# A change to a kernel

A Trainium2 kernel in Tile for eight cores. Each change is traced through the code before it is run; then its result is given, and at the end why.

## The inputs

From the reference program:

~~~python
D_MODEL = 1024
BATCH = 1
SEQ = 256
DEPTH = 2
N_MIXERS = 2
HEAD_DIM = 64
N_HEADS = D_MODEL // HEAD_DIM
ATTN_WIDTH = N_HEADS * HEAD_DIM
ROPE_THETA = 10000.0
NORM_EPS = 1e-6
NSA_KV_HEADS = 2
NSA_GROUP = N_HEADS // NSA_KV_HEADS
NSA_KV_WIDTH = NSA_KV_HEADS * HEAD_DIM
NSA_BRANCHES = 3
CMP_LEN = 32
CMP_STRIDE = 16
CMP_HIDDEN = 256
SLC_LEN = 64
SLC_TOP = 16
WIN_LEN = 512
NSA_IN = ATTN_WIDTH + 6 * NSA_KV_WIDTH + ATTN_WIDTH + NSA_BRANCHES * N_HEADS
SLC_Q_BLOCK = 32
WIN_Q_BLOCK = 128
DIL_PATTERNS = ((128, 1), (512, 4), (2048, 16))
DIL_GROUP_HEADS = (N_HEADS - 2 * (N_HEADS // 3), N_HEADS // 3, N_HEADS // 3)
DIL_IN = 4 * ATTN_WIDTH
DIL_Q_BLOCK = 32
kernel_name = "hybrid_nsa_dilated_adaln_trunk"
_drawn_inputs = setup_float32
def setup_float32(seed: int = 0) -> dict:
    key = jax.random.key(0)
    ks = jax.random.split(key, 16)
    n_a = len(range(0, DEPTH, N_MIXERS))
    n_b = len(range(1, DEPTH, N_MIXERS))
    D = D_MODEL
    def nrm(k, shape, s):
        return jax.random.normal(k, shape, jnp.float32) * s
    return {
        "x": nrm(ks[0], (BATCH, SEQ, D), 1.0),
        "c": nrm(ks[1], (BATCH, D), 1.0),
        "norm_g": 1.0 + nrm(ks[2], (DEPTH, D), 0.05),
        "ada_w": nrm(ks[3], (DEPTH, D, 3 * D), 0.5 * D ** -0.5),
        "ada_b": nrm(ks[4], (DEPTH, 3 * D), 0.02),
        "nsa_w_in": nrm(ks[5], (n_a, D, NSA_IN), D ** -0.5),
        "nsa_pe_k": nrm(ks[6], (n_a, CMP_LEN, HEAD_DIM), 0.1),
        "nsa_pe_v": nrm(ks[7], (n_a, CMP_LEN, HEAD_DIM), 0.1),
        "nsa_ck_w1": nrm(ks[8], (n_a, CMP_LEN * HEAD_DIM, CMP_HIDDEN), (CMP_LEN * HEAD_DIM) ** -0.5),
        "nsa_ck_w2": nrm(ks[9], (n_a, CMP_HIDDEN, HEAD_DIM), CMP_HIDDEN ** -0.5),
        "nsa_cv_w1": nrm(ks[10], (n_a, CMP_LEN * HEAD_DIM, CMP_HIDDEN), (CMP_LEN * HEAD_DIM) ** -0.5),
        "nsa_cv_w2": nrm(ks[11], (n_a, CMP_HIDDEN, HEAD_DIM), CMP_HIDDEN ** -0.5),
        "nsa_w_out": nrm(ks[12], (n_a, ATTN_WIDTH, D), ATTN_WIDTH ** -0.5),
        "dil_w_in": nrm(ks[13], (n_b, D, DIL_IN), D ** -0.5),
        "dil_w_out": nrm(ks[14], (n_b, ATTN_WIDTH, D), ATTN_WIDTH ** -0.5),
        "final_g": 1.0 + nrm(ks[15], (D,), 0.05),
    }
def setup_float32(seed=0):
    import zlib
    import numpy as np
    out = dict(_drawn_inputs(seed))
    spreads = {}
    factors = {'norm_g': 5.12,
     'ada_b': 4.402,
     'nsa_pe_k': 8.0,
     'nsa_pe_v': 8.0,
     'nsa_ck_w1': 4.085,
     'nsa_ck_w2': 4.026}
    for name, (base, spread) in spreads.items():
        noise = np.random.default_rng([zlib.crc32(name.encode()), seed]).standard_normal(out[name].shape)
        drawn = base * np.exp(spread * noise) if base else spread * noise
        out[name] = jnp.asarray(drawn.astype(out[name].dtype))
    for name, factor in factors.items():
        out[name] = (out[name] * factor).astype(out[name].dtype)
    return out
def setup_inputs():
    return {k: jnp.asarray(v).astype(jnp.bfloat16) for k, v in setup_float32(0).items()}
~~~

## The kernel

This version passes the check below. Parts that the changes do not touch are left out, as marked.

~~~python
import numpy as np
import ml_dtypes
import concourse.bass as bass
from concourse import mybir
BF = mybir.dt.bfloat16
FH = mybir.dt.float16
F32 = mybir.dt.float32
FR = mybir.dt.float32r
ACT = mybir.ActivationFunctionType
ALU = mybir.AluOpType
AX = mybir.AxisListType
GROUPS = [list(range(8))]
BIG = -1.0e30
ALL8 = ("core_a", "core_b", "hbm")
IN4 = ("core_b", "hbm")
def input_shard_spec():
    return {
        "ada_w": (None, None, ALL8),
        "ada_b": (None, ALL8),
        "nsa_ck_w1": (None, IN4, None),
        "nsa_cv_w1": (None, IN4, None),
        "nsa_pe_k": (None, IN4, None),
        "nsa_pe_v": (None, IN4, None),
    }
def _bf(a):
    return np.ascontiguousarray(np.asarray(a, np.float32).astype(ml_dtypes.bfloat16))
# ... lines 27 to 84 left out
def kernel(tc, ins, outs):
    nc = tc.nc
    V, S, P, T, SP = nc.vector, nc.scalar, nc.gpsimd, nc.tensor, nc.sync
    dr = {k: nc.inline_tensor(v, name="c_" + k) for k, v in _consts().items()}
    with tc.sbuf_pool(name="sb", bufs=1) as sb, tc.psum_pool(name="ps", bufs=8) as ps, tc.manual_schedule():
        def tl(name, shape, dt=F32):
            return sb.tile(shape, dt, name=name)
        def bank(name, shape, dt=F32):
            return ps.tile(shape, dt, name=name, tag="bank")
        def hold(dst, src):
            V.tensor_copy(dst, src)
        class Hub:
            pass
        hub = Hub()
        def open_hub(outs_):
            hub.outs = outs_
            hub.cm = tc.collective(replica_groups=GROUPS, shared_outs=outs_, sems=len(outs_))
            hub.cc = hub.cm.__enter__()
            hub.n = 0
        def send(dst, src, **kw):
            k = hub.n
            hub.n += 1
            inc = hub.cc.remote_dma_broadcast_einops(dst, src, remote_sem=hub.cc.sems[k], **kw)
            return k, inc, dst
        def recv(tok):
            k, inc, dst = tok
            hub.cc.wait_inc(hub.cc.sems[k], inc, acquire=[dst])
        AGP = dict(repeat="R p f -> S p R f")
        A2A = dict(rearrange="R p S f -> S p R f")
        def mm(out, lhsT, rhs, start, stop, **kw):
            T.matmul(out, lhsT, rhs, start=start, stop=stop, skip_group_check=True, **kw)
# ... lines 116 to 120 left out
        ada = tl("ada", [128, 2, 8, 384], BF)
# ... lines 122 to 124 left out
        wq = tl("wq", [128, 8, 128], BF)
        wv = tl("wv", [128, 8, 262], BF)
# ... lines 127 to 135 left out
        wo0 = tl("wo0", [128, 8, 128], BF)
# ... lines 137 to 139 left out
        wd = tl("wd", [128, 8, 4, 128], BF)
        for t in range(2):
            SP.dma_start(out=x_sb[:, t, :], in_=ins["x"][0, 128 * t:128 * t + 128, :])
        S.dma_start(out=rowc[:], in_=ins["c"][0].rearrange("(c p) -> c p", p=128))
        S.dma_start(out=bfc[:, 0:128], in_=dr["bfc"][:, 0:128])
        def load_ada(l, h0, h1):
            for hh in range(h0, h1):
                SP.dma_start(out=ada[:, l, 2 * hh:2 * hh + 2, :],
                             in_=ins["ada_w"][l, 256 * hh:256 * hh + 256, :].rearrange("(c p) n -> p c n", p=128))
        def cols(off, n):
            return w_in[:, bass.ds(off, n)].rearrange("(c p) n -> p c n", p=128)
# ... lines 151 to 160 left out
        def loads_w1():
# ... lines 162 to 171 left out
            for i in range(2):
                SP.dma_start(out=wv[:, 4 * i:4 * i + 4, 134:262],
                             in_=cols(pid * 128 + 1792, 128)[:, 4 * i:4 * i + 4, :])
            for i in range(2):
                SP.dma_start(out=wv[:, :, 64 * i:64 * i + 64], in_=cols(g4 * 64 + (1024 + 384 + 256 * i), 64))
            SP.dma_start(out=wv[:, :, 128:134], in_=cols(pid * 6 + 2816, 6))
            for i in range(2):
                SP.dma_start(out=w2[:, :, i, :], in_=ins["nsa_ck_w2"][0].rearrange("(c p) d -> p c d", p=128))
            SP.dma_start(out=w2[:, :, 2, :], in_=ins["nsa_cv_w2"][0].rearrange("(c p) d -> p c d", p=128))
        wdl = ins["dil_w_in"][0].rearrange("(c p) (k n) -> p c k n", p=128, k=4)
        def load_wd(ids):
            for i in ids:
                for c in range(0, 8, 4):
                    SP.dma_start(out=wd[:, c:c + 4, i, :], in_=wdl[:, c:c + 4, i, bass.ds(pid * 128, 128)])
        def loads_w2():
            load_ada(1, 0, 4)
            wsrc = ins["nsa_w_out"][0].rearrange("(c p) n -> p c n", p=128)
            for i in range(2):
                SP.dma_start(out=wo0[:, 4 * i:4 * i + 4, :],
                             in_=wsrc[:, 4 * i:4 * i + 4, bass.ds(pid * 128, 128)])
            load_wd((1, 0))
        def loads_w3():
            load_wd((2, 3))
            SP.dma_start(out=corec[:], in_=dr["corec"][bass.ds(pid, 1), :, :].rearrange("a p n -> (a p) n"))
            SP.dma_start(out=selb[:], in_=dr["selb"][:, :].rearrange("p (a b) -> p a b", a=2))
            SP.dma_start(out=repj[:], in_=dr["repj"][:, 0:128])
            SP.dma_start(out=cn[:], in_=dr["repj"][:, 128:144])
            src = ins["dil_w_out"][0].rearrange("(c p) n -> p c n", p=128)
            for c in range(8):
                SP.dma_start(out=wo1[:, c, :], in_=src[:, c, :])
            for j in range(4):
                SP.dma_start(out=fgb[32 * j:32 * j + 32, :],
                             in_=ins["final_g"][256 * j:256 * j + 256].unsqueeze(0).to_broadcast([32, 256]))
        idb = bfc[:, 0:128]
        caus = bfc[:, 128:256]
        causT = bfc[:, 256:384]
        cs_sb = tl("cs_sb", [128, 512])
        cosT = cs_sb[:, 0:256]
        sinT = cs_sb[:, 256:512]
        cmpm = f32c[:].rearrange("p (a t n) -> p a t n", a=2, t=2)
        sel4 = smalls[:, 0:512].rearrange("p (a b) -> p a b", a=4)
        selm = smalls[:, 512:640]
        modall = [tl("mod0", [128, 8, 3]), tl("mod1", [128, 8, 3])]
        evp = tl("evp", [128, 8, 60])
        ozr = tl("ozr", [128, 2, 8, 128], FH)
        evh = tl("evh", [128, 2, 8, 128], BF)
        evl = tl("evl", [128, 8, 256], BF)
        evs = tl("evs", [128, 8, 2])
        xr = tl("xr", [128, 8, 32])
        ozr1 = tl("ozr1", [128, 8, 96], FH)
        evo = tl("evo", [128, 8, 256], BF)
        open_hub([modall[0][:], evp[:], modall[1][:], ozr[:, 0], ozr[:, 1], evh[:, 0], evh[:, 1], evs[:], evl[:],
                  xr[:], ozr1[:], evo[0:64], evo[64:128]])
        fz = tl("fz", [128, 512], BF)
        V.memset(fz[:], 0.0)
        nfill = [0]
        def fill(n):
            nfill[0] += 1
            f = bank("fill%d" % nfill[0], [128, 512])
            for _ in range(n):
                mm(f[:], fz[:, 0:128], fz[:], True, True)
        warm = tl("warm", [128, 2])
        V.memset(warm[:], 0.0)
        S.activation(warm[:, 1:2], warm[:, 0:1], ACT.Exp)
        pidS = S.partition_id()
        pidV = V.partition_id()
        pidT = T.partition_id()
# ... lines 239 to 246 left out
        vaug = tl("vaug", [128, 2, 2, 65], FH)
# ... lines 248 to 252 left out
        ones1 = tl("ones1", [128, 128])
# ... lines 254 to 267 left out
        idf = tl("idf", [128, 128])
        perm = tl("perm", [128, 128])
# ... lines 270 to 293 left out
        ms = tl("ms", [128, 2])
        V.tensor_scalar(ms[:], ss[:, 0:2], 1.0 / 1024.0, 1e-6, ALU.mult, ALU.add)
        V.scalar_tensor_tensor(sc[:, :, 1], sc32[:], 0.5, sc[:, :, 0], ALU.mult, ALU.subtract)
        rstd = tl("rstd", [128, 2])
# ... lines 298 to 303 left out
        A = [tl("A0", [128, 8]), tl("A1", [128, 8])]
        fl = [m[:].rearrange("p r j -> p (r j)") for m in modall]
        m3 = [tl("m30", [128, 3]), tl("m31", [128, 3])]
        def mod_mm(l):
            mp = bank("mp%d" % l, [128, 3, 2])
            for j in range(3):
                mm(mp[:, j, 0:1], rowb[:], idb[0:6, 3 * l + j:3 * l + j + 1], j == 0, False)
            for c in range(8):
                for j in range(3):
                    mm(mp[:, j, :], ada[:, l, c, 128 * j:128 * j + 128], sc[:, c, :], False, c == 7)
            return mp
        def mod_sum(l, mp):
            V.tensor_reduce(m3[l][:], mp[:], axis=AX.X, op=ALU.add)
        def mod_ag(l):
            recv(send(modall[l][:], m3[l][:], **AGP))
        def mod_a(l):
            V.scalar_tensor_tensor(A[l][:], fl[l][:, 8:16], 1.0, gT[:, l, :], ALU.add, ALU.mult)
# ... lines 321 to 337 left out
        hhi = tl("hhi", [128, 8, 256], FH)
        hf = tl("hf", [128, 8, 256], FR)
        wkcf = tl("wkcf", [128, 8, 128], FR)
        wksf = tl("wksf", [128, 8, 128], FR)
        wqf = tl("wqf", [128, 8, 128], FR)
# ... lines 343 to 347 left out
        for cc2 in range(4):
            xh = bank("xh%d" % cc2, [128, 2, 256])
            for c in (2 * cc2, 2 * cc2 + 1):
                for t in range(2):
                    for i in range(2):
                        mm(xh[:, c % 2, 128 * t:128 * t + 128], x_sb[:, t, 128 * c:128 * c + 128],
                           dg[:, t, i, :], (i == 0), (i == 1))
                xhs.append(xh[:, c % 2, :])
        cs_ps = bank("cs_ps", [128, 512])
        mm(cs_ps[:, 0:256], csc[:, 512:640], csc[:, 0:256], True, True)
        mm(cs_ps[:, 256:512], csc[:, 640:768], csc[:, 256:512], True, True)
        order = (0, 2, 1, 3, 4, 6, 5, 7)
        for c in order:
            if (c // 2) % 2:
                V.tensor_scalar(hf[:, c, :], xhs[c], A[0][:, c:c + 1], fl[0][:, c:c + 1], ALU.mult, ALU.add)
            else:
                S.activation(hf[:, c, :], xhs[c], ACT.Identity, bias=fl[0][:, c:c + 1], scale=A[0][:, c:c + 1])
        S.activation(cs_sb[:], cs_ps[:], ACT.Copy)
        for c in range(4):
            V.tensor_copy(hhi[:, c, :], hf[:, c, :])
        pkc = bank("pkc", [128, 256])
        pks = bank("pks", [128, 256])
        pq = bank("pq", [128, 256])
        def proj(o, w, c):
            mm(o[:], w[:, c, :], hf[:, c, :], c == order[0], c == order[-1])
        for c in order:
            proj(pkc, wkcf, c)
        for c in range(8):
            proj(pks, wksf, c)
        for i in range(2):
            S.activation(wqf[:, 4 * i:4 * i + 4], wq[:, 4 * i:4 * i + 4], ACT.Copy)
        kcs = tl("kcs", [128, 2, 240], FH)
        S.activation(kcs[:, 0, 0:232], pkc[:, bass.ds((pidS % 4) * 8, 232)], ACT.Copy)
        V.tensor_tensor(kcs[:, 1, 0:232], pkc[:, bass.ds((pidV % 4) * 8, 232)], kcs[:, 0, 0:232], ALU.subtract)
        x32 = tl("x32", [128, 2, 256])
        rr = tl("rr", [128, 2, 256], FR)
        ta = tl("ta", [128, 2, 256])
        tb = tl("tb", [128, 2, 256])
        S.activation(x32[:, 0, :], pks[:], ACT.Copy)
        P.tensor_tensor(ta[:, 0, :], x32[:, 0, :], cosT, ALU.mult)
        for c in range(4, 8):
            P.tensor_copy(hhi[:, c, :], hf[:, c, :])
        for c in order:
            proj(pq, wqf, c)
        pet_ps = bank("pet_ps", [128, 8], BF)
        T.transpose(pet_ps[:], pe[:], idb[0:8, 0:8])
        peT = tl("peT", [128, 8], BF)
        V.tensor_copy(peT[:], pet_ps[:])
        kx = tl("kx", [128, 256], FR)
        sw = [bank("sw0", [128, 256]), bank("sw1", [128, 256])]
        mm(sw[0][:], perm[:], x32[:, 0, :], True, True)
        S.activation(x32[:, 1, :], pq[:], ACT.Copy)
        q32 = x32[:, 1, :]
        qr = rr[:, 1, :]
        kr = rr[:, 0, :]
        pre_ps = [bank("pre_k", [128, 2, 2, 16]), bank("pre_v", [128, 2, 2, 16])]
        prev = kcs[:].rearrange("p a (n s) -> p a n s", s=16)
        def compress(kv):
            r0 = 64 * kv
            first = True
            for l in range(8):
                for ch in range(2):
                    lw = w1[r0:r0 + 64, l, 128 * ch:128 * ch + 128]
                    mm(pre_ps[kv][:, ch, :, 0:15], lw, prev[r0:r0 + 64, :, 0:15, l], first, l == 7)
                    first = False
                    mm(pre_ps[kv][:, ch, 0, 15:16], lw, peT[r0:r0 + 64, l:l + 1], False, l == 7)
        part = tl("part", [128, 2, 2, 15])
        peb = tl("peb", [128, 2, 2])
        def comp_red(kv):
            V.tensor_reduce(part[:, kv], pre_ps[kv][:, :, :, 0:15].rearrange("p c a n -> p c n a"),
                            axis=AX.X, op=ALU.add)
            V.tensor_copy(peb[:, kv, :], pre_ps[kv][:, :, 0, 15])
        compress(0)
        mm(sw[1][:], perm[:], x32[:, 1, :], True, True)
        compress(1)
        V.tensor_tensor(tb[:, 0, :], sw[0][:], sinT, ALU.mult)
        V.tensor_tensor(rr[:, 0, :], ta[:, 0, :], tb[:, 0, :], ALU.add)
        S.activation(kx[64:128, :], rr[0:64, 0, :], ACT.Copy)
        S.activation(kx[0:64, :], rr[64:128, 0, :], ACT.Copy)
        V.tensor_tensor(ta[:, 1, :], x32[:, 1, :], cosT, ALU.mult)
        V.tensor_tensor(tb[:, 1, :], sw[1][:], sinT, ALU.mult)
        V.tensor_tensor(rr[:, 1, :], ta[:, 1, :], tb[:, 1, :], ALU.add)
        comp_red(0)
        comp_red(1)
        V.tensor_tensor(part[:], part[:], peb[:].unsqueeze(3).to_broadcast([128, 2, 2, 15]), ALU.add)
        hold(ada[0:1, 1, 0, 0:1], part[0:1, 0, 0, 0:1])
        loads_w2()
        tk_evp = send(evp[:], part[:].rearrange("p a b c -> p (a b c)"), **AGP)
        recv(tk_evp)
        def kk(h, b):
            return kr if h == b else kx[:]
        negm = tl("negm", [128, 2, 4], BF)
        def s_max(t, h):
            nk = 128 * (t + 1)
            s = bank("s%d%d" % (t, h), [128, 2, 256])
            hs = slice(64 * h, 64 * h + 64)
            for b in (h, 1 - h):
                mm(s[:, b, 0:nk], qr[hs, 128 * t:128 * t + 128], kk(h, b)[hs, 0:nk], (b == h), False)
            for b in range(2):
                mm(s[:, b, 128 * t:128 * t + 128], idb, caus, False, True)
            V.tensor_reduce(negm[:, t, 2 * h:2 * h + 2], s[:, :, 0:nk], axis=AX.X, op=ALU.max, negate=True)
        pv = bank("pv", [128, 2, 134])
        pz = bank("pz", [128, 256])
        gtt = tl("gtt", [128, 2, 6])
        gt = tl("gt", [128, 2, 6])
        def v_mm(t):
            for c in range(8):
                mm(pv[:, t, :], hhi[:, c, 128 * t:128 * t + 128], wv[:, c, 0:134], c == 0, c == 7)
        s_max(1, 0)
        s_max(1, 1)
        for c in range(4):
            mm(pz[:], wv[:, c, 134:262], hhi[:, c, :], c == 0, c == 7)
        s_max(0, 0)
        for c in range(4, 8):
            mm(pz[:], wv[:, c, 134:262], hhi[:, c, :], c == 0, c == 7)
        s_max(0, 1)
        zt = tl("zt", [128, 256])
        z32 = tl("z32", [128, 256])
        S.activation(zt[:], pz[:], ACT.Tanh, scale=0.5)
        S.activation(z32[:], pz[:], ACT.Copy, scale=0.5)
        v_mm(0)
        nm_ps = bank("nm_ps", [4, 2, 128], BF)
        for t in (1, 0):
            T.transpose(nm_ps[:, t, :], negm[:, t, :], idb)
        V.tensor_copy(nmT[0:4, :], nm_ps[:].rearrange("p t q -> p (t q)"))
        v_mm(1)
        S.activation(gtt[:], pv[:, :, 128:134], ACT.Tanh, scale=0.5)
        S.activation(vaug[:, :, :, 0:64], pv[:, :, 0:128].rearrange("p t (b d) -> p t b d", b=2), ACT.Copy)
        xres = tl("xres", [128, 256])
        gcol = tl("gcol", [128, 1])
        pre = tl("pre", [128, 60])
        pth = tl("pth", [128, 60])
        hid32 = tl("hid32", [128, 60])
        hidh = tl("hidh", [128, 2, 2, 2, 15], FH)
        P0 = tl("P0", [128, 2, 2, 256], FH)
        P1 = tl("P1", [128, 2, 2, 128], FH)
        def scores_0(h, st0):
            hs = slice(64 * h, 64 * h + 64)
            for b in range(2):
                mm(st0[:, b, :], kk(h, b)[hs, 0:128], qr[hs, :], (b == 0), False)
            for b in range(2):
                mm(st0[:, b, 0:128], idb, causT, False, False)
            for b in range(2):
                mm(st0[:, b, :], sel4[:, 2 * h + b, :], nmT[:], False, True)
        def scores_1(h, st1):
            hs = slice(64 * h, 64 * h + 64)
            for b in range(2):
                mm(st1[:, b, :], kk(h, b)[hs, 128:256], qr[hs, 128:256], (b == 0), False)
            for b in range(2):
                mm(st1[:, b, :], idb, causT, False, False)
            for b in range(2):
                mm(st1[:, b, :], sel4[:, 2 * h + b, :], nmT[:, 128:256], False, True)
# ... lines 500 to 504 left out
        scores_1(0, st1A)
        V.tensor_reduce(pre[:], evp[:, bass.ds((pidV // 4) * 4, 4), :].rearrange("p r f -> p f r"), axis=AX.X, op=ALU.add)
        S.activation(pth[:], pre[:], ACT.Tanh, scale=0.5)
        S.activation(P1[:, 0], st1A[:], ACT.Exp, scale=0.125)
        V.scalar_tensor_tensor(hid32[:], pth[:], 1.0, pre[:], ALU.add, ALU.mult)
        hv = hid32[:].rearrange("p (a b c) -> p a b c", a=2, b=2)
        V.tensor_copy(hidh[:, 0], hv)
        V.tensor_tensor(hidh[:, 1], hv, hidh[:, 0], ALU.subtract)
        st0B = bank("st0B", [128, 2, 256])
        st1B = bank("st1B", [128, 2, 128])
        scores_0(1, st0B)
        S.activation(P0[:, 1], st0B[:], ACT.Exp, scale=0.125)
        scores_1(1, st1B)
        S.activation(P1[:, 1], st1B[:], ACT.Exp, scale=0.125)
        kc_ps = bank("kc_ps", [128, 16])
        n = 0
        for ch in range(2):
            for i in range(2):
# ... lines 523 to 529 left out
        for h in range(2):
            V.tensor_scalar(kbd[64 * h:64 * h + 64, h, :], kc_ps[64 * h:64 * h + 64, 0:15], 0.5, None, ALU.mult)
        sc_ps = bank("sc_ps", [128, 2, 2, 15])
        fill(1)
        for t in range(2):
            mm(sc_ps[:, t].rearrange("p h n -> p (h n)"), q32[:, 128 * t:128 * t + 128],
               kbd[:].rearrange("p h n -> p (h n)"), True, True)
        scm = tl("scm", [128, 2, 2, 15])
        mxc = tl("mxc", [128, 2, 2])
        V.tensor_copy(xres[:], xo[:])
        V.tensor_copy(gcol[:], fl[0][:, bass.ds(pidV + 16, 1)])
        V.tensor_tensor(scm[:], sc_ps[:], cmpm[:, 0].unsqueeze(2).to_broadcast([128, 2, 2, 15]), ALU.add)
        V.tensor_reduce(mxc[:], scm[:], axis=AX.X, op=ALU.max)
        V.tensor_tensor(scm[:], scm[:], mxc[:].unsqueeze(3).to_broadcast([128, 2, 2, 15]), ALU.subtract)
        S.activation(scm[:], scm[:], ACT.Exp, scale=0.125)
        V.tensor_scalar(gt[:], gtt[:], 0.5, 0.5, ALU.mult, ALU.add)
        gtv = gt[:].rearrange("p t (h b) -> p t h b", h=2)
        denc = tl("denc", [128, 2, 2])
        V.tensor_reduce(denc[:], scm[:], axis=AX.X, op=ALU.add)
        cfc = tl("cfc", [128, 2, 2])
        V.reciprocal(cfc[:], denc[:])
        V.tensor_tensor(cfc[:], cfc[:], gtv[:, :, :, 0], ALU.mult)
        V.tensor_tensor(cfc[:], cfc[:], cmpm[:, 1, :, 0:1].to_broadcast([128, 2, 2]), ALU.mult)
        V.tensor_tensor(ec[:, :, :, 0:15], scm[:], cfc[:].unsqueeze(3).to_broadcast([128, 2, 2, 15]), ALU.mult)
        for h in range(2):
            V.tensor_scalar(vbd[32 * h:32 * h + 15, 64 * h:64 * h + 64], vc_ps[32 * h:32 * h + 15, :], 0.5, None,
                            ALU.mult)
        mp1 = mod_mm(1)
        mod_sum(1, mp1)
        mod_ag(1)
        V.scalar_tensor_tensor(sz[:], zt[:], 1.0, z32[:], ALU.add, ALU.mult)
        et_ps = bank("et_ps", [64, 2, 128], FH)
        fill(1)
        for t in range(2):
            T.transpose(et_ps[:, t, :], ec[:, t].rearrange("p h n -> p (h n)"), idh[:])
        ecT = tl("ecT", [64, 256], FH)
        S.activation(ecT[:], et_ps[:].rearrange("p t q -> p (t q)"), ACT.Copy)
        ob = [bank("o0", [128, 4, 65]), bank("o1", [128, 4, 65])]
        for t in range(2):
            for b in range(2):
                for h in range(2):
                    mm(ob[t][:, 2 * b + h, :], P0[:, h, b, 128 * t:128 * t + 128], vaug[:, 0, b, :],
                       b == 0 and h == 0, t == 0)
                    if t == 1:
                        mm(ob[t][:, 2 * b + h, :], P1[:, h, b, :], vaug[:, 1, b, :], False, True)
        ozT = tl("ozT", [128, 2, 128], FH)
        om = tl("om", [128, 2, 4, 64], FH)
        cf = tl("cf", [128, 2, 2, 2])
        yT = bank("yT", [128, 256])
        xn = tl("xn", [128, 256])
        sq = tl("sq", [128, 256])
        hs2 = tl("hs2", [128, 2, 256], BF)
        st = tl("st", [128, 2])
        toks = []
        for t in range(2):
            V.reciprocal(cf[:, t], ob[t][:, :, 64].rearrange("p (b h) -> p b h", h=2))
        for t in range(2):
            V.tensor_tensor(cf[:, t], cf[:, t], gtv[:, t, :, 1:3].rearrange("p h b -> p b h"), ALU.mult)
        for t in range(2):
            V.tensor_tensor(om[:, t], ob[t][:, :, 0:64],
                            cf[:, t].rearrange("p b h -> p (b h)").unsqueeze(2).to_broadcast([128, 4, 64]), ALU.mult)
        fill(3)
        for t in range(2):
            ozp = bank("ozp%d" % t, [128, 128])
# ... lines 594 to 599 left out
        a1own = tl("a1own", [128, 1])
        V.tensor_scalar(a1own[:], fl[1][:, bass.ds(pidV + 8, 1)], 1.0, None, ALU.add)
        g1own = tl("g1own", [128, 1])
        V.tensor_copy(g1own[:], gT[:, 1, bass.ds(pidV, 1)])
        V.tensor_tensor(a1own[:], a1own[:], g1own[:], ALU.mult)
        bhl = tl("bhl", [128, 8, 2], BF)
        V.tensor_copy(bhl[:, :, 0], fl[1][:, 0:8])
        V.tensor_tensor(bhl[:, :, 1], fl[1][:, 0:8], bhl[:, :, 0], ALU.subtract)
        bw_ps = bank("bw_ps", [128, 4, 2])
        bw = tl("bw", [128, 4])
        for t in range(2):
            recv(toks[t])
        def bias_mm(ids, first):
            for i in ids:
                for c in range(8):
                    mm(bw_ps[:, i, :], wd[:, c, i, :], bhl[:, c, :], first and i == ids[0] and c == 0, c == 7)
        fill(5)
        stp = bank("stp", [128, 2])
        toks = []
        for t in range(2):
            ts = slice(128 * t, 128 * t + 128)
            for r in range(8):
                mm(yT[:, ts], wo0[:, r, :], ozr[:, t, r, :], r == 0, r == 7)
            V.scalar_tensor_tensor(xn[:, ts], yT[:, ts], gcol[:, 0:1], xres[:, ts], ALU.mult, ALU.add)
            V.tensor_scalar(hs2[:, 0, ts], xn[:, ts], a1own[:, 0:1], None, ALU.mult)
            S.activation(sq[:, ts], xn[:, ts], ACT.Square)
            toks.append(send(evh[:, t], hs2[:, 0, ts], **AGP))
        for t in range(2):
            ts = slice(128 * t, 128 * t + 128)
            mm(stp[:, t:t + 1], sq[:, ts], ones1[:, 0:1], True, True)
            V.scalar_tensor_tensor(hs2[:, 1, ts], xn[:, ts], a1own[:, 0:1], hs2[:, 0, ts], ALU.mult, ALU.subtract)
        V.tensor_copy(st[:], stp[:])
        bias_mm((0, 1), True)
        fill(4)
        toks.append(send(evs[:], st[:], **AGP))
        toks.append(send(evl[:], hs2[:, 1, :], **AGP))
        hold(wd[0:1, 0, 2, 0:1], hs2[0:1, 1, 255:256])
        loads_w3()
        toks.append(send(xr[:], xn[:].rearrange("p (s f) -> p s f", s=8), **A2A))
        for t in range(3):
            recv(toks[t])
        ms1 = tl("ms1", [128, 2])
        V.tensor_reduce(ms1[:], evs[:].rearrange("p r t -> p t r"), axis=AX.X, op=ALU.add)
        V.tensor_scalar(ms1[:], ms1[:], 1.0 / 1024.0, 1e-6, ALU.mult, ALU.add)
        rs1 = tl("rs1", [128, 2])
        P.tensor_tensor(rs1[:], ms1[:], nhalf[:], ALU.pow)
        recv(toks[3])
        pk1 = bank("pk1", [128, 256])
        pq1 = bank("pq1", [128, 256])
        def proj_hi(o, i):
            for c in range(8):
                mm(o[:], wd[:, c, i, :], evh[:, :, c, :], c == 0, False)
        def proj_lo(o, i):
            for c in range(8):
                mm(o[:], wd[:, c, i, :], evl[:, c, :], False, c == 7)
        proj_hi(pk1, 1)
        proj_hi(pq1, 0)
        dgr = tl("dgr", [128, 2, 128])
        for t in range(2):
            V.tensor_scalar(dgr[:, t, :], idf[:], rs1[:, t:t + 1], None, ALU.mult)
        proj_lo(pk1, 1)
        rb_ps = bank("rb_ps", [128, 256])
        mm(rb_ps[:], ones1[:], dgr[:].rearrange("p t q -> p (t q)"), True, True)
        rbc = tl("rbc", [128, 256])
        S.activation(rbc[:], rb_ps[:], ACT.Copy)
        proj_lo(pq1, 0)
        V.tensor_reduce(bw[:, 0:2], bw_ps[:, 0:2, :], axis=AX.X, op=ALU.add)
        u32 = tl("u32", [128, 2, 256])
        y32 = tl("y32", [128, 2, 256])
        ta1 = tl("ta1", [128, 2, 256])
        tb1 = tl("tb1", [128, 2, 256])
        rr1 = tl("rr1", [128, 2, 256], FR)
        V.tensor_tensor(u32[:, 1, :], pk1[:], rbc[:], ALU.mult)
        S.activation(y32[:, 1, :], u32[:, 1, :], ACT.Identity, bias=bw[:, 1:2])
        V.tensor_tensor(u32[:, 0, :], pq1[:], rbc[:], ALU.mult)
        S.activation(y32[:, 0, :], u32[:, 0, :], ACT.Identity, bias=bw[:, 0:1])
        pv1 = bank("pv1", [128, 2, 128])
        pz1 = bank("pz1", [128, 256])
        sw1 = [bank("sw10", [128, 256]), bank("sw11", [128, 256])]
        for c in range(8):
            mm(pv1[:, 0, :], evh[:, 0, c, :], wd[:, c, 2, :], c == 0, c == 7)
        mm(sw1[1][:], perm[:], y32[:, 1, :], True, True)
        for c in range(8):
            mm(pv1[:, 1, :], evh[:, 1, c, :], wd[:, c, 2, :], c == 0, c == 7)
        mm(sw1[0][:], perm[:], y32[:, 0, :], True, True)
        for c in range(8):
            mm(pz1[:], wd[:, c, 3, :], evh[:, :, c, :], c == 0, c == 7)
        bias_mm((2, 3), False)
        P.tensor_tensor(ta1[:, 1, :], y32[:, 1, :], cosT, ALU.mult)
        V.tensor_tensor(tb1[:, 1, :], sw1[1][:], sinT, ALU.mult)
        V.tensor_tensor(ta1[:, 0, :], y32[:, 0, :], cosT, ALU.mult)
        V.tensor_tensor(rr1[:, 1, :], ta1[:, 1, :], tb1[:, 1, :], ALU.add)
        V.tensor_tensor(tb1[:, 0, :], sw1[0][:], sinT, ALU.mult)
        V.tensor_tensor(rr1[:, 0, :], ta1[:, 0, :], tb1[:, 0, :], ALU.add)
        recv(toks[4])
        qr1 = rr1[:, 0, :]
        kr1 = rr1[:, 1, :]
        for t in range(2):
            S.activation(vaug1[:, t, :, 0:64], pv1[:, t, :].rearrange("p (h d) -> p h d", h=2), ACT.Copy,
                         scale=rs1[:, t:t + 1])
        V.tensor_reduce(bw[:, 2:4], bw_ps[:, 2:4, :], axis=AX.X, op=ALU.add)
        bzh = tl("bzh", [128, 1])
        V.tensor_scalar(bzh[:], bw[:, 3:4], 0.5, None, ALU.mult)
        zu = tl("zu", [128, 256])
        V.tensor_tensor(zu[:], pz1[:], rbc[:], ALU.mult)
        zt1 = tl("zt1", [128, 256])
        z321 = tl("z321", [128, 256])
        S.activation(zt1[:], zu[:], ACT.Tanh, scale=0.5, bias=bzh[:, 0:1])
        S.activation(z321[:], zu[:], ACT.Identity, scale=0.5, bias=bzh[:, 0:1])
        mk = corec[:, 0:1536].rearrange("p (a h n) -> p a h n", a=2, h=2)
# ... lines 710 to 766 left out
        V.scalar_tensor_tensor(pay[:, :, 0:32], ozp1[:].rearrange("p (s f) -> p s f", s=8), bw[:, 2:3],
                               sz1[:].rearrange("p (s f) -> p s f", s=8), ALU.add, ALU.mult)
        S.activation(x1n[:], xnat[:], ACT.Copy)
        gp = bank("gp", [8, 128])
        T.transpose(gp[:], fl[1][:, 16:24], idf[:])
        gs = tl("gs", [8, 128])
        S.activation(gs[:], gp[:], ACT.Copy)
        gb = bank("gb", [128, 2, 128])
        for b in range(2):
            mm(gb[:, b, :], selb[:, b, :], gs[:], True, True)
        gateb = tl("gateb", [128, 256])
        S.activation(gateb[:], gb[:].rearrange("p b n -> p (b n)"), ACT.Copy, scale=3.0)
        bm = tl("bm", [128, 128])
        P.tensor_copy(bm[:], bfc[:, 384:512])
        fill(4)
        recv(send(ozr1[:], pay[:], **A2A))
        mn = bank("mn", [32, 2, 16])
        for r in range(8):
# ... lines 785 to 789 left out
        mnb = tl("mnb", [32, 1])
        V.tensor_reduce(mnb[:], mn[:, 0, :], axis=AX.X, op=ALU.min)
        dcn = tl("dcn", [32, 16])
        V.tensor_tensor(dcn[:], mn[:, 1, :], cn[:], ALU.mult)
# ... lines 794 to 834 left out
        toks = [send(evo[64 * i:64 * i + 64], fin[64 * i:64 * i + 64], **AGP) for i in range(2)]
# ... lines 836 to 841 left out
~~~

## The check

Each version is built for the chip and then run in the instruction-level simulator with its race detector on. The run must end, and the outputs must be finite and agree with the reference within bounds. A version can fail by a data race, a semaphore race, a deadlock, NaN or inf, wrong values, a read of memory that it has not written, or a refusal by the build. The simulator fills memory that was never written with NaN and refuses most reads of bytes that still belong to an earlier tile. Tile gives a tile its slot at its first write; tiles of one tag take their slots in the order in which the code first writes them, while other ready work may be reordered; a deadlock over slots is found when the kernel is built.

## Change 1, to the kernel above

~~~diff
--- before.py
+++ after.py
@@ -183,15 +183,16 @@
             for i in ids:
                 for c in range(0, 8, 4):
                     SP.dma_start(out=wd[:, c:c + 4, i, :], in_=wdl[:, c:c + 4, i, bass.ds(pid * 128, 128)])
+        def loads_w2a():
+            load_ada(1, 0, 4)
         def loads_w2():
-            load_ada(1, 0, 4)
             wsrc = ins["nsa_w_out"][0].rearrange("(c p) n -> p c n", p=128)
             for i in range(2):
                 SP.dma_start(out=wo0[:, 4 * i:4 * i + 4, :],
                              in_=wsrc[:, 4 * i:4 * i + 4, bass.ds(pid * 128, 128)])
-            load_wd((1, 0))
+            load_wd((1, 0, 2))
         def loads_w3():
-            load_wd((2, 3))
+            load_wd((3,))
             SP.dma_start(out=corec[:], in_=dr["corec"][bass.ds(pid, 1), :, :].rearrange("a p n -> (a p) n"))
             SP.dma_start(out=selb[:], in_=dr["selb"][:, :].rearrange("p (a b) -> p a b", a=2))
             SP.dma_start(out=repj[:], in_=dr["repj"][:, 0:128])
@@ -214,13 +215,12 @@
         modall = [tl("mod0", [128, 8, 3]), tl("mod1", [128, 8, 3])]
         evp = tl("evp", [128, 8, 60])
         ozr = tl("ozr", [128, 2, 8, 128], FH)
-        evh = tl("evh", [128, 2, 8, 128], BF)
-        evl = tl("evl", [128, 8, 256], BF)
+        evh = tl("evh", [128, 2, 8, 128], FH)
         evs = tl("evs", [128, 8, 2])
         xr = tl("xr", [128, 8, 32])
         ozr1 = tl("ozr1", [128, 8, 96], FH)
         evo = tl("evo", [128, 8, 256], BF)
-        open_hub([modall[0][:], evp[:], modall[1][:], ozr[:, 0], ozr[:, 1], evh[:, 0], evh[:, 1], evs[:], evl[:],
+        open_hub([modall[0][:], evp[:], modall[1][:], ozr[:, 0], ozr[:, 1], evh[:, 0], evh[:, 1], evs[:],
                   xr[:], ozr1[:], evo[0:64], evo[64:128]])
         fz = tl("fz", [128, 512], BF)
         V.memset(fz[:], 0.0)
@@ -363,7 +363,7 @@
             else:
                 S.activation(hf[:, c, :], xhs[c], ACT.Identity, bias=fl[0][:, c:c + 1], scale=A[0][:, c:c + 1])
         S.activation(cs_sb[:], cs_ps[:], ACT.Copy)
-        for c in range(4):
+        for c in range(2):
             V.tensor_copy(hhi[:, c, :], hf[:, c, :])
         pkc = bank("pkc", [128, 256])
         pks = bank("pks", [128, 256])
@@ -374,29 +374,33 @@
             proj(pkc, wkcf, c)
         for c in range(8):
             proj(pks, wksf, c)
-        for i in range(2):
-            S.activation(wqf[:, 4 * i:4 * i + 4], wq[:, 4 * i:4 * i + 4], ACT.Copy)
         kcs = tl("kcs", [128, 2, 240], FH)
-        S.activation(kcs[:, 0, 0:232], pkc[:, bass.ds((pidS % 4) * 8, 232)], ACT.Copy)
-        V.tensor_tensor(kcs[:, 1, 0:232], pkc[:, bass.ds((pidV % 4) * 8, 232)], kcs[:, 0, 0:232], ALU.subtract)
         x32 = tl("x32", [128, 2, 256])
         rr = tl("rr", [128, 2, 256], FR)
         ta = tl("ta", [128, 2, 256])
         tb = tl("tb", [128, 2, 256])
+        kx = tl("kx", [128, 256], FR)
+        sw = [bank("sw0", [128, 256]), bank("sw1", [128, 256])]
+        S.activation(wqf[:, 0:4], wq[:, 0:4], ACT.Copy)
+        S.activation(wqf[:, 4:6], wq[:, 4:6], ACT.Copy)
+        V.tensor_copy(wqf[:, 6:8], wq[:, 6:8])
+        V.tensor_copy(hhi[:, 2, :], hf[:, 2, :])
         S.activation(x32[:, 0, :], pks[:], ACT.Copy)
-        P.tensor_tensor(ta[:, 0, :], x32[:, 0, :], cosT, ALU.mult)
+        for c in order[0:6]:
+            proj(pq, wqf, c)
+        mm(sw[0][:], perm[:], x32[:, 0, :], True, True)
+        for c in order[6:8]:
+            proj(pq, wqf, c)
+        S.activation(kcs[:, 0, 0:232], pkc[:, bass.ds((pidS % 4) * 8, 232)], ACT.Copy)
+        V.tensor_tensor(ta[:, 0, :], x32[:, 0, :], cosT, ALU.mult)
+        V.tensor_tensor(kcs[:, 1, 0:232], pkc[:, bass.ds((pidV % 4) * 8, 232)], kcs[:, 0, 0:232], ALU.subtract)
         for c in range(4, 8):
             P.tensor_copy(hhi[:, c, :], hf[:, c, :])
-        for c in order:
-            proj(pq, wqf, c)
+        P.tensor_copy(hhi[:, 3, :], hf[:, 3, :])
+        S.activation(x32[:, 1, :], pq[:], ACT.Copy)
         pet_ps = bank("pet_ps", [128, 8], BF)
         T.transpose(pet_ps[:], pe[:], idb[0:8, 0:8])
         peT = tl("peT", [128, 8], BF)
-        V.tensor_copy(peT[:], pet_ps[:])
-        kx = tl("kx", [128, 256], FR)
-        sw = [bank("sw0", [128, 256]), bank("sw1", [128, 256])]
-        mm(sw[0][:], perm[:], x32[:, 0, :], True, True)
-        S.activation(x32[:, 1, :], pq[:], ACT.Copy)
         q32 = x32[:, 1, :]
         qr = rr[:, 1, :]
         kr = rr[:, 0, :]
@@ -417,23 +421,18 @@
             V.tensor_reduce(part[:, kv], pre_ps[kv][:, :, :, 0:15].rearrange("p c a n -> p c n a"),
                             axis=AX.X, op=ALU.add)
             V.tensor_copy(peb[:, kv, :], pre_ps[kv][:, :, 0, 15])
+        V.tensor_tensor(tb[:, 0, :], sw[0][:], sinT, ALU.mult)
+        V.tensor_copy(peT[:], pet_ps[:])
+        V.tensor_tensor(rr[:, 0, :], ta[:, 0, :], tb[:, 0, :], ALU.add)
+        mm(sw[1][:], perm[:], x32[:, 1, :], True, True)
         compress(0)
-        mm(sw[1][:], perm[:], x32[:, 1, :], True, True)
-        compress(1)
-        V.tensor_tensor(tb[:, 0, :], sw[0][:], sinT, ALU.mult)
-        V.tensor_tensor(rr[:, 0, :], ta[:, 0, :], tb[:, 0, :], ALU.add)
         S.activation(kx[64:128, :], rr[0:64, 0, :], ACT.Copy)
         S.activation(kx[0:64, :], rr[64:128, 0, :], ACT.Copy)
         V.tensor_tensor(ta[:, 1, :], x32[:, 1, :], cosT, ALU.mult)
         V.tensor_tensor(tb[:, 1, :], sw[1][:], sinT, ALU.mult)
         V.tensor_tensor(rr[:, 1, :], ta[:, 1, :], tb[:, 1, :], ALU.add)
-        comp_red(0)
-        comp_red(1)
-        V.tensor_tensor(part[:], part[:], peb[:].unsqueeze(3).to_broadcast([128, 2, 2, 15]), ALU.add)
-        hold(ada[0:1, 1, 0, 0:1], part[0:1, 0, 0, 0:1])
-        loads_w2()
-        tk_evp = send(evp[:], part[:].rearrange("p a b c -> p (a b c)"), **AGP)
-        recv(tk_evp)
+        hold(ada[0:1, 1, 0, 0:1], tb[0:1, 1, 0:1])
+        loads_w2a()
         def kk(h, b):
             return kr if h == b else kx[:]
         negm = tl("negm", [128, 2, 4], BF)
@@ -454,25 +453,23 @@
             for c in range(8):
                 mm(pv[:, t, :], hhi[:, c, 128 * t:128 * t + 128], wv[:, c, 0:134], c == 0, c == 7)
         s_max(1, 0)
+        s_max(0, 0)
         s_max(1, 1)
-        for c in range(4):
-            mm(pz[:], wv[:, c, 134:262], hhi[:, c, :], c == 0, c == 7)
-        s_max(0, 0)
-        for c in range(4, 8):
-            mm(pz[:], wv[:, c, 134:262], hhi[:, c, :], c == 0, c == 7)
         s_max(0, 1)
-        zt = tl("zt", [128, 256])
-        z32 = tl("z32", [128, 256])
-        S.activation(zt[:], pz[:], ACT.Tanh, scale=0.5)
-        S.activation(z32[:], pz[:], ACT.Copy, scale=0.5)
-        v_mm(0)
+        compress(1)
         nm_ps = bank("nm_ps", [4, 2, 128], BF)
         for t in (1, 0):
             T.transpose(nm_ps[:, t, :], negm[:, t, :], idb)
         V.tensor_copy(nmT[0:4, :], nm_ps[:].rearrange("p t q -> p (t q)"))
-        v_mm(1)
-        S.activation(gtt[:], pv[:, :, 128:134], ACT.Tanh, scale=0.5)
-        S.activation(vaug[:, :, :, 0:64], pv[:, :, 0:128].rearrange("p t (b d) -> p t b d", b=2), ACT.Copy)
+        comp_red(0)
+        comp_red(1)
+        V.tensor_tensor(part[:], part[:], peb[:].unsqueeze(3).to_broadcast([128, 2, 2, 15]), ALU.add)
+        hold(wo0[0:1, 0, 0:1], part[0:1, 0, 0, 0:1])
+        loads_w2()
+        tk_evp = send(evp[:], part[:].rearrange("p a b c -> p (a b c)"), **AGP)
+        recv(tk_evp)
+        zt = tl("zt", [128, 256])
+        z32 = tl("z32", [128, 256])
         xres = tl("xres", [128, 256])
         gcol = tl("gcol", [128, 1])
         pre = tl("pre", [128, 60])
@@ -516,6 +513,10 @@
         S.activation(P0[:, 1], st0B[:], ACT.Exp, scale=0.125)
         scores_1(1, st1B)
         S.activation(P1[:, 1], st1B[:], ACT.Exp, scale=0.125)
+        for t in range(2):
+            v_mm(t)
+        S.activation(gtt[:], pv[:, :, 128:134], ACT.Tanh, scale=0.5)
+        S.activation(vaug[:, :, :, 0:64], pv[:, :, 0:128].rearrange("p t (b d) -> p t b d", b=2), ACT.Copy)
         kc_ps = bank("kc_ps", [128, 16])
         n = 0
         for ch in range(2):
@@ -530,18 +531,33 @@
         for h in range(2):
             V.tensor_scalar(kbd[64 * h:64 * h + 64, h, :], kc_ps[64 * h:64 * h + 64, 0:15], 0.5, None, ALU.mult)
         sc_ps = bank("sc_ps", [128, 2, 2, 15])
-        fill(1)
+        mp1 = mod_mm(1)
         for t in range(2):
             mm(sc_ps[:, t].rearrange("p h n -> p (h n)"), q32[:, 128 * t:128 * t + 128],
                kbd[:].rearrange("p h n -> p (h n)"), True, True)
         scm = tl("scm", [128, 2, 2, 15])
         mxc = tl("mxc", [128, 2, 2])
+        for c in range(8):
+            mm(pz[:], wv[:, c, 134:262], hhi[:, c, :], c == 0, c == 7)
+        dgr0 = tl("dgr0", [128, 2, 128])
+        rb0_ps = bank("rb0_ps", [128, 256])
+        rbc0 = tl("rbc0", [128, 256])
+        for t in range(2):
+            V.tensor_scalar(dgr0[:, t, :], idf[:], rstd[:, t:t + 1], None, ALU.mult)
+        mm(rb0_ps[:], ones1[:], dgr0[:].rearrange("p t q -> p (t q)"), True, True)
+        inv0 = tl("inv0", [128, 2])
+        V.tensor_tensor(inv0[:], ms[:], rstd[:], ALU.mult)
+        mod_sum(1, mp1)
+        mod_ag(1)
         V.tensor_copy(xres[:], xo[:])
         V.tensor_copy(gcol[:], fl[0][:, bass.ds(pidV + 16, 1)])
         V.tensor_tensor(scm[:], sc_ps[:], cmpm[:, 0].unsqueeze(2).to_broadcast([128, 2, 2, 15]), ALU.add)
         V.tensor_reduce(mxc[:], scm[:], axis=AX.X, op=ALU.max)
         V.tensor_tensor(scm[:], scm[:], mxc[:].unsqueeze(3).to_broadcast([128, 2, 2, 15]), ALU.subtract)
         S.activation(scm[:], scm[:], ACT.Exp, scale=0.125)
+        S.activation(zt[:], pz[:], ACT.Tanh, scale=0.5)
+        S.activation(z32[:], pz[:], ACT.Copy, scale=0.5)
+        S.activation(rbc0[:], rb0_ps[:], ACT.Copy)
         V.tensor_scalar(gt[:], gtt[:], 0.5, 0.5, ALU.mult, ALU.add)
         gtv = gt[:].rearrange("p t (h b) -> p t h b", h=2)
         denc = tl("denc", [128, 2, 2])
@@ -554,9 +570,6 @@
         for h in range(2):
             V.tensor_scalar(vbd[32 * h:32 * h + 15, 64 * h:64 * h + 64], vc_ps[32 * h:32 * h + 15, :], 0.5, None,
                             ALU.mult)
-        mp1 = mod_mm(1)
-        mod_sum(1, mp1)
-        mod_ag(1)
         V.scalar_tensor_tensor(sz[:], zt[:], 1.0, z32[:], ALU.add, ALU.mult)
         et_ps = bank("et_ps", [64, 2, 128], FH)
         fill(1)
@@ -577,8 +590,10 @@
         cf = tl("cf", [128, 2, 2, 2])
         yT = bank("yT", [128, 256])
         xn = tl("xn", [128, 256])
-        sq = tl("sq", [128, 256])
-        hs2 = tl("hs2", [128, 2, 256], BF)
+        sq = tl("sq", [128, 256], BF)
+        hs2 = tl("hs2", [128, 256], FH)
+        onec = tl("onec", [128, 1], BF)
+        V.memset(onec[:], 1.0)
         st = tl("st", [128, 2])
         toks = []
         for t in range(2):
@@ -613,7 +628,7 @@
             for i in ids:
                 for c in range(8):
                     mm(bw_ps[:, i, :], wd[:, c, i, :], bhl[:, c, :], first and i == ids[0] and c == 0, c == 7)
-        fill(5)
+        fill(3)
         stp = bank("stp", [128, 2])
         toks = []
         for t in range(2):
@@ -621,21 +636,28 @@
             for r in range(8):
                 mm(yT[:, ts], wo0[:, r, :], ozr[:, t, r, :], r == 0, r == 7)
             V.scalar_tensor_tensor(xn[:, ts], yT[:, ts], gcol[:, 0:1], xres[:, ts], ALU.mult, ALU.add)
-            V.tensor_scalar(hs2[:, 0, ts], xn[:, ts], a1own[:, 0:1], None, ALU.mult)
+            V.scalar_tensor_tensor(hs2[:, ts], xn[:, ts], a1own[:, 0:1], rbc0[:, ts], ALU.mult, ALU.mult)
             S.activation(sq[:, ts], xn[:, ts], ACT.Square)
-            toks.append(send(evh[:, t], hs2[:, 0, ts], **AGP))
-        for t in range(2):
-            ts = slice(128 * t, 128 * t + 128)
-            mm(stp[:, t:t + 1], sq[:, ts], ones1[:, 0:1], True, True)
-            V.scalar_tensor_tensor(hs2[:, 1, ts], xn[:, ts], a1own[:, 0:1], hs2[:, 0, ts], ALU.mult, ALU.subtract)
+            toks.append(send(evh[:, t], hs2[:, ts], **AGP))
+            if t == 0:
+                bias_mm((0, 1), True)
+        for t in range(2):
+            mm(stp[:, t:t + 1], sq[:, 128 * t:128 * t + 128], onec[:], True, True)
         V.tensor_copy(st[:], stp[:])
-        bias_mm((0, 1), True)
-        fill(4)
         toks.append(send(evs[:], st[:], **AGP))
-        toks.append(send(evl[:], hs2[:, 1, :], **AGP))
-        hold(wd[0:1, 0, 2, 0:1], hs2[0:1, 1, 255:256])
+        hold(wd[0:1, 0, 3, 0:1], st[0:1, 0:1])
         loads_w3()
         toks.append(send(xr[:], xn[:].rearrange("p (s f) -> p s f", s=8), **A2A))
+        V.tensor_reduce(bw[:, 0:2], bw_ps[:, 0:2, :], axis=AX.X, op=ALU.add)
+        bp_ps = bank("bp_ps", [128, 2])
+        mm(bp_ps[:], perm[:], bw[:, 0:2], True, True)
+        bp = tl("bp", [128, 2])
+        V.tensor_copy(bp[:], bp_ps[:])
+        rb1 = tl("rb1", [128, 2, 256])
+        for i in (1, 0):
+            V.tensor_scalar(rb1[:, i, :], cosT, bw[:, i:i + 1], None, ALU.mult)
+            V.scalar_tensor_tensor(rb1[:, i, :], sinT, bp[:, i:i + 1], rb1[:, i, :], ALU.mult, ALU.add)
+        fill(2)
         for t in range(3):
             recv(toks[t])
         ms1 = tl("ms1", [128, 2])
@@ -644,54 +666,49 @@
         rs1 = tl("rs1", [128, 2])
         P.tensor_tensor(rs1[:], ms1[:], nhalf[:], ALU.pow)
         recv(toks[3])
-        pk1 = bank("pk1", [128, 256])
-        pq1 = bank("pq1", [128, 256])
-        def proj_hi(o, i):
-            for c in range(8):
-                mm(o[:], wd[:, c, i, :], evh[:, :, c, :], c == 0, False)
-        def proj_lo(o, i):
-            for c in range(8):
-                mm(o[:], wd[:, c, i, :], evl[:, c, :], False, c == 7)
-        proj_hi(pk1, 1)
-        proj_hi(pq1, 0)
-        dgr = tl("dgr", [128, 2, 128])
-        for t in range(2):
-            V.tensor_scalar(dgr[:, t, :], idf[:], rs1[:, t:t + 1], None, ALU.mult)
-        proj_lo(pk1, 1)
-        rb_ps = bank("rb_ps", [128, 256])
-        mm(rb_ps[:], ones1[:], dgr[:].rearrange("p t q -> p (t q)"), True, True)
-        rbc = tl("rbc", [128, 256])
-        S.activation(rbc[:], rb_ps[:], ACT.Copy)
-        proj_lo(pq1, 0)
-        V.tensor_reduce(bw[:, 0:2], bw_ps[:, 0:2, :], axis=AX.X, op=ALU.add)
-        u32 = tl("u32", [128, 2, 256])
+        p1 = [bank("pq1", [128, 256]), bank("pk1", [128, 256])]
+        pv1 = bank("pv1", [128, 2, 128])
+        pz1 = bank("pz1", [128, 256])
+        sw1 = [bank("sw10", [128, 256]), bank("sw11", [128, 256])]
+        for t in range(2):
+            for i in (1, 0):
+                for c in range(8):
+                    mm(p1[i][:, 128 * t:128 * t + 128], wd[:, c, i, :], evh[:, t, c, :], c == 0, c == 7)
         y32 = tl("y32", [128, 2, 256])
         ta1 = tl("ta1", [128, 2, 256])
         tb1 = tl("tb1", [128, 2, 256])
         rr1 = tl("rr1", [128, 2, 256], FR)
-        V.tensor_tensor(u32[:, 1, :], pk1[:], rbc[:], ALU.mult)
-        S.activation(y32[:, 1, :], u32[:, 1, :], ACT.Identity, bias=bw[:, 1:2])
-        V.tensor_tensor(u32[:, 0, :], pq1[:], rbc[:], ALU.mult)
-        S.activation(y32[:, 0, :], u32[:, 0, :], ACT.Identity, bias=bw[:, 0:1])
-        pv1 = bank("pv1", [128, 2, 128])
-        pz1 = bank("pz1", [128, 256])
-        sw1 = [bank("sw10", [128, 256]), bank("sw11", [128, 256])]
+        dgr = tl("dgr", [128, 2, 128])
+        V.tensor_tensor(rs1[:], rs1[:], inv0[:], ALU.mult)
+        for t in range(2):
+            V.tensor_scalar(dgr[:, t, :], idf[:], rs1[:, t:t + 1], None, ALU.mult)
+        rb_ps = bank("rb_ps", [128, 256])
+        S.activation(y32[:, 1, :], p1[1][:], ACT.Copy)
+        S.activation(y32[:, 0, :], p1[0][:], ACT.Copy)
         for c in range(8):
             mm(pv1[:, 0, :], evh[:, 0, c, :], wd[:, c, 2, :], c == 0, c == 7)
         mm(sw1[1][:], perm[:], y32[:, 1, :], True, True)
+        mm(rb_ps[:], ones1[:], dgr[:].rearrange("p t q -> p (t q)"), True, True)
+        mm(sw1[0][:], perm[:], y32[:, 0, :], True, True)
         for c in range(8):
             mm(pv1[:, 1, :], evh[:, 1, c, :], wd[:, c, 2, :], c == 0, c == 7)
-        mm(sw1[0][:], perm[:], y32[:, 0, :], True, True)
         for c in range(8):
             mm(pz1[:], wd[:, c, 3, :], evh[:, :, c, :], c == 0, c == 7)
         bias_mm((2, 3), False)
-        P.tensor_tensor(ta1[:, 1, :], y32[:, 1, :], cosT, ALU.mult)
-        V.tensor_tensor(tb1[:, 1, :], sw1[1][:], sinT, ALU.mult)
-        V.tensor_tensor(ta1[:, 0, :], y32[:, 0, :], cosT, ALU.mult)
+        rbc = tl("rbc", [128, 256])
+        S.activation(rbc[:], rb_ps[:], ACT.Copy)
+        cosr = tl("cosr", [128, 256])
+        sinr = tl("sinr", [128, 256])
+        V.tensor_tensor(sinr[:], rb_ps[:], sinT, ALU.mult)
+        V.tensor_tensor(cosr[:], rb_ps[:], cosT, ALU.mult)
+        V.tensor_tensor(tb1[:, 1, :], sw1[1][:], sinr[:], ALU.mult)
+        V.tensor_tensor(ta1[:, 1, :], y32[:, 1, :], cosr[:], ALU.mult)
+        P.tensor_tensor(tb1[:, 1, :], tb1[:, 1, :], rb1[:, 1, :], ALU.add)
+        V.tensor_tensor(tb1[:, 0, :], sw1[0][:], sinr[:], ALU.mult)
+        V.tensor_tensor(ta1[:, 0, :], y32[:, 0, :], cosr[:], ALU.mult)
         V.tensor_tensor(rr1[:, 1, :], ta1[:, 1, :], tb1[:, 1, :], ALU.add)
-        V.tensor_tensor(tb1[:, 0, :], sw1[0][:], sinT, ALU.mult)
+        V.tensor_tensor(tb1[:, 0, :], tb1[:, 0, :], rb1[:, 0, :], ALU.add)
         V.tensor_tensor(rr1[:, 0, :], ta1[:, 0, :], tb1[:, 0, :], ALU.add)
-        recv(toks[4])
         qr1 = rr1[:, 0, :]
         kr1 = rr1[:, 1, :]
         for t in range(2):
@@ -778,7 +795,7 @@
         S.activation(gateb[:], gb[:].rearrange("p b n -> p (b n)"), ACT.Copy, scale=3.0)
         bm = tl("bm", [128, 128])
         P.tensor_copy(bm[:], bfc[:, 384:512])
-        fill(4)
+        fill(1)
         recv(send(ozr1[:], pay[:], **A2A))
         mn = bank("mn", [32, 2, 16])
         for r in range(8):
~~~

### Trace

1. Hunks in order.
- Loads: `loads_w2a` takes `load_ada(1, 0, 4)`; `wd` index 2 moves from `loads_w3` to `loads_w2`.
- Hub: `evh` becomes FH, `evl` goes, 12 shared outputs instead of 13.
- First projections: `hhi` copies split 0-1 V, 2 V, 3-7 P; `wqf` split between S and V; `sw0` goes inside the `pq` chain.
- Compression: `compress(1)`, `comp_red`, `loads_w2`, the `evp` send and its receive move behind `s_max`; a new hold reads `tb`.
- Layer 0: `pv` goes after the scores, `pz` after `sc_ps`; `mod_mm(1)` moves up; new `dgr0`, `rb0_ps`, `rbc0`, `inv0`.
- Layer 1: `hs2` FH, `sq` BF, `onec`, `bias_mm((0, 1))` at t = 0, `bp`, `rb1`, `cosr`, `sinr`; `u32`, `proj_hi`, `proj_lo` go; fills shrink.

2. Are all weights loaded still, and before use? `load_wd((1, 0, 2))` plus `load_wd((3,))` covers 0 to 3. `ada` layer 1 receives hh = 0..3, so chunks 0..7, before `mp1 = mod_mm(1)`. The holds write `ada[0:1, 1, 0, 0:1]`, `wo0[0:1, 0, 0:1]` and `wd[0:1, 0, 3, 0:1]`; each element is in a region that the following DMA overwrites, and Tile orders that write after write. The sources `tb[0:1, 1, 0:1]`, `part` and `st` are written just before their holds. No hold leaves a stray value.

3. Do semaphores still match shared outputs? `send` uses `hub.n` in order: mod0 0, evp 1, mod1 2, ozr halves 3 and 4, evh halves 5 and 6, evs 7, xr 8, ozr1 9, evo 10 and 11. The list after removal has exactly that order, and `sems=len(outs_)` is 12. In layer 1 `toks` is evh0, evh1, evs, xr. The loop takes 0..2 and `recv(toks[3])` now takes xr, so dropping `recv(toks[4])` loses no wait. Each semaphore has one send. The evp send still precedes the mod1 send.

4. Is everything in the reordered first part written before it is read? `pq` uses chunks 0, 2, 1, 3, 4, 6 before `sw0` and 5, 7 after. `wqf[:, 0:4]`, `4:6` and `6:8` are all written above. The `sw0` start flag acts on another bank, so the `pq` chain keeps its bits. `kcs` is written before `compress(0)`; its largest read column is 14*16+7 = 231, inside 0:232. `peT` is copied before `compress(0)`. `sw1` reads `x32[:, 1, :]` after the S copy from `pq`. `kx` and both `rr` halves precede `s_max`. `hhi` chunk 3 comes from P, so all eight chunks exist before `v_mm`. `ta[:, 0, :]` moves to V with SBUF operands.

5. Does the bank tag run out of its 8 slots? In program order: `xo`, `pkc`, `pq`, `sw0` make four after `pks` is copied out. Then `sw1` and `pre_k`; each `s` tile is reduced at once, and `xo`, `pre_k`, `pre_v`, `nm_ps` make four. Around `sc_ps` the live ones are `xo`, `vc_ps`, `mp1`, `sc_ps`, `pz`, `rb0_ps`: six, with `kc_ps` already read. In layer 1 `bw_ps` stays; `yT`, `stp`, `bp_ps` and fills fit beside it. At the end `bw_ps`, `pv1`, `sw11`, `rb_ps`, `sw10`, `pz1` are six, because the two `y32` copies that free `pk1` and `pq1` stand before `pv1`'s first matmul. No first write needs a slot whose last reader comes later in the code. Lines 500-504 and 523-529 are left out, with a few score and compression banks in them.

6. Do accumulation flags break? The Trainium skill on PSUM says a start clears the bits, not the data, of the whole bank in the written quadrants. For `p1[i]` at t = 1 the start clears bits while columns 0:128 are finished, so their data stays. `yT` and `pv` have the same form. `bias_mm((0, 1), True)` starts only at i = 0, c = 0; i = 1 finds clear bits and overwrites, and so do 2 and 3 later, in the same bank with no other start. `bias_mm` between the two `yT` halves is in another bank. `stp` columns are single matmuls.

7. Are the new operands legal? `hs2` and `evh` are both FH, so the broadcast keeps its dtype and size. `wd` BF against `evh` FH is a 16-bit pair like `wo0` with `ozr`, and neither side is fp32. `sq` with `onec` is BF with BF. `bp_ps` takes fp32 `perm` and `bw`; `rb0_ps` takes fp32 `ones1` and `dgr0`. `cosr` and `sinr` have one PSUM input each, and the S read of `rb_ps` for `rbc` is in the same bank; Tile serializes engines on one bank. The P add of `tb1` and `rb1` is SBUF only. No reduction writes a 16-bit output.

8. Is the layer 1 scale right? `rb0_ps` at column 128t+q is `rstd[q, t]`, the layout of `xn`'s tokens. So `hs2 = xn * a1own * rstd`. Then `inv0 = ms * rstd`, which is 1/rstd if `rstd` is ms to the power -0.5; the line that computes `rstd` is left out, though its later twin `rs1` has that form. `rs1` is multiplied by `inv0` before `dgr`, before `rbc` and before `vaug1`, so q, k, v and z all undo the factor. The statistic uses unscaled `xn`.

9. Is moving the bias past the rotation right? Formerly y = u*r + b, then y*cos + perm(y)*sin. Now `ta1 = y32 * r*cos`, `tb1 = perm(y32) * r*sin`, and `rb1 = cos*bw + sin*bp` with `bp` through the same `perm`. The rotation is linear and r depends on the token column alone, so the sum is equal. `bw[:, 0:2]` is reduced before `bp_ps`, and `rb1` is finished before both adds. `bw[:, 2:4]` still comes after `bias_mm((2, 3), False)`.

10. Does one FH copy suffice for the high and low BF pair? Q and k lose bits: from about 16 to 11. With norm gains near 5, q and k entries are of order 5 to 10; an FH rounding of about 1.4e-4 rms relative gives score errors near 0.01, a percent-level change of a weight at most. V and z had only the BF high part, so they gain. Pre-scaling by `rstd` keeps values near 5 to 20, far inside fp16 range. BF squares summed over 1024 features average their rounding away. The NSA score matmuls keep FR and fp32 q and k operands.

11. Is an engine wait cycle possible through the later `recv(tk_evp)`? The evp data is read only at `pre`, after the receive. `loads_w2` waits on `part`, which needs `pre_k`, `pre_v` and nothing that SP loads afterwards. `mod_ag(1)` needs `ada` layer 1, queued earlier on SP with a hold on `tb`. Bias matmuls need `wd` 0 and 1 from `loads_w2`, ahead of `loads_w3`. No edge runs backwards.

12. Space: `evl` 4096, `u32` 2048 and 1024 from `hs2` and `sq` leave; `rb1` 2048, `dgr0`, `rbc0`, `cosr`, `sinr` 1024 each enter with small tiles, so the total falls.

13. Weighing: no certain fault was found. The riskiest new access is the FH `evh` with its `rstd` factor, closed by `V.tensor_tensor(rs1[:], rs1[:], inv0[:], ALU.mult)` ahead of every use. The remaining risk is accuracy against unseen bounds. The forecast is a pass.

Verdict before the run: it passes the check (chance of passing: 86 in 100).

### Result

The version passed the check.

## Why change 1 passed

A near version read memory that it had not written, or went out of bounds:

~~~text
concourse.bass_interp.WorkerFailure: Worker process crashed during simulation: 1 (exit code 1), 2 (exit code 1), 3 (exit code 1), 4 (exit code 1), 5 (exit code 1), 6 (exit code 1), 7 (exit code 1), 8 (exit code 1)
Worker 1 raised RuntimeError: Attempt to read data for sbuf tensor peT_413 (id: 83) accessed memory that's uninitialized
(The other workers' errors are in this exception's `raised`, and on stderr.)
~~~

From that version to this one:

~~~diff
--- before.py
+++ after.py
@@ -422,9 +422,9 @@
                             axis=AX.X, op=ALU.add)
             V.tensor_copy(peb[:, kv, :], pre_ps[kv][:, :, 0, 15])
+        V.tensor_tensor(tb[:, 0, :], sw[0][:], sinT, ALU.mult)
+        V.tensor_copy(peT[:], pet_ps[:])
+        V.tensor_tensor(rr[:, 0, :], ta[:, 0, :], tb[:, 0, :], ALU.add)
         mm(sw[1][:], perm[:], x32[:, 1, :], True, True)
         compress(0)
-        V.tensor_tensor(tb[:, 0, :], sw[0][:], sinT, ALU.mult)
-        V.tensor_tensor(rr[:, 0, :], ta[:, 0, :], tb[:, 0, :], ALU.add)
-        V.tensor_copy(peT[:], pet_ps[:])
         S.activation(kx[64:128, :], rr[0:64, 0, :], ACT.Copy)
         S.activation(kx[0:64, :], rr[64:128, 0, :], ACT.Copy)
~~~

The place most easily broken is `peT`. `compress(kv)` reads it in `mm(pre_ps[kv][:, ch, 0, 15:16], lw, peT[r0:r0 + 64, l:l + 1], False, l == 7)`, and that column becomes `peb`, which is added to `part` and sent as `evp`. The change takes the copy `V.tensor_copy(peT[:], pet_ps[:])` from its old place beside the transpose and puts it among the rotation instructions, close to `compress(0)`.

The version shown keeps that copy between the `tb[:, 0, :]` and `rr[:, 0, :]` instructions, ahead of `compress(0)`. Tile finds dependences from the accesses in the order in which the code makes them, so the matmul waits for the copy.

In the near version the three V instructions stood after `compress(0)`. The matmul then had no earlier writer to wait for, and the later copy could only be ordered behind the read. The message names `peT_413` as uninitialized. The reading matmul is the one quoted, in `compress(0)`: it is the only read of `peT` that stands before the copy in that version. The other moved lines supply `rr` for `kx` and stand ahead of those reads in both versions. The rule comes from the code order and the message.

On a chip. No chip run of this version is shown, and a pass in the simulator leaves that open.

The trace in hindsight. The forecast was right. Step 4 decided it: "`peT` is copied before `compress(0)`", although step 13 named `evh` as the riskiest access.

Step 7 is false in "No reduction writes a 16-bit output": `negm` is BF and `s_max` reduces into it with `ALU.max`.

Step 10's "about 1.4e-4 rms relative" is too low: rounding to 11 significant bits gives about 2e-4 for values spread evenly in logarithm. Its value ranges were estimates; the result settles that accuracy stayed within the check.

Step 3 rested partly on left-out lines for the `mod_ag(0)` and `ozr` sends, step 5 for `vc_ps`, step 8 for `rstd`.

To carry over. When a change moves the copy that fills an SBUF tile next to a helper that reads the tile, check that the copy stands before the helper's first call, not merely before its definition's results are used.
